# A change to a kernel

A Trainium2 kernel in Tile. Each change is traced through the code before it is run; then its result is given, and at the end why.

## The inputs

From the reference program:

~~~python
D_MODEL = 1024
BATCH = 1
SEQ = 1024
DEPTH = 1
D_MIX = D_MODEL
D_ATTN = D_MIX // 2
D_POOL = D_MIX - D_ATTN
HEAD_DIM = 64
N_Q_HEADS = D_ATTN // HEAD_DIM
N_KV_HEADS = 2
Q_PER_KV = N_Q_HEADS // N_KV_HEADS
D_KV = N_KV_HEADS * HEAD_DIM
WINDOW = 128
BLOCK = 128
N_BUCKETS = 32
MAX_DISTANCE = 128
POOL_WINDOWS = (2, 4, 8, 16)
N_POOL_GROUPS = len(POOL_WINDOWS)
POOL_GROUP = D_POOL // N_POOL_GROUPS
D_IN = 2 * D_ATTN + 2 * D_KV + 2 * D_POOL
EPS = 1e-6
NEG = -1e30
CHUNK = 64
N_PREV_CHUNKS = 8
BAND_CHUNKS = N_PREV_CHUNKS + 1
N_HEADS = 16
D_ATTN_2 = N_HEADS * HEAD_DIM
D_CONV = D_MODEL
CONV_WIDTH = 3
MAX_REL = 256
D_FF = 4 * D_MODEL
N_BRANCHES = 2
NEG_INF = -1e30
_drawn_inputs = setup_inputs
def setup_inputs(seed=0):
    out = dict(first_inputs(seed))
    for name, value in second_inputs(seed + 1).items():
        if name != "x":
            out[name + "_2"] = value
    return out
def setup_inputs(seed=0):
    import zlib
    import numpy as np
    out = dict(_drawn_inputs(seed))
    spreads = {}
    factors = {'attn_sink': 8.0,
     'q_norm_g_2': 8.0,
     'k_norm_g_2': 8.0,
     'rel_bias_2': 3.345,
     'conv_b_2': 7.381,
     'b_gate_2': 8.0}
    for name, (base, spread) in spreads.items():
        noise = np.random.default_rng([zlib.crc32(name.encode()), seed]).standard_normal(out[name].shape)
        drawn = base * np.exp(spread * noise) if base else spread * noise
        out[name] = __import__('jax').numpy.asarray(drawn.astype(out[name].dtype))
    for name, factor in factors.items():
        out[name] = (out[name] * factor).astype(out[name].dtype)
    return out
~~~

## The kernel

This version passes the check below. Parts that the changes do not touch are left out, as marked.

~~~python
import heapq
import math
from collections import deque
from contextlib import ExitStack
import numpy as np
import concourse.bass as bass
import concourse.tile as tile
from concourse import mybir
from concourse.masks import make_identity
F16 = mybir.dt.float16
F32 = mybir.dt.float32
AF = mybir.ActivationFunctionType
ALU = mybir.AluOpType
AX = mybir.AxisListType
P = 128
S = 1024
D = 1024
# ... lines 18 to 21 left out
SA = 16.0
SW = 256.0
SC = 128.0
IP = 1.0 / (SA * SW)
L1 = 512
L2 = 768
def pieces(n, step=512):
    return [(a, min(a + step, n)) for a in range(0, n, step)]
class Feeder:
    def __init__(self):
        self.q = deque()
        self.pace = 1e9
        self.acc = 0.0
# ... lines 35 to 42 left out
    def spread(self, window):
        self.pace = window / max(1, len(self.q))
    def flush(self):
        while self.q:
            self.q.popleft()()
        self.acc = 0.0
class Later:
    def __init__(self):
        self.q = []
        self.n = 0
        self.now = 0.0
    def after(self, ns, f):
        self.n += 1
        heapq.heappush(self.q, (self.now + ns, self.n, f))
# ... lines 57 to 60 left out
    def flush(self):
        while self.q:
            t, _, f = heapq.heappop(self.q)
            self.now = max(self.now, t)
            f()
def body(ctx, tc, ins, out):
    nc = tc.nc
    uid = [0]
    def nm(s):
        uid[0] += 1
        return f"{s}_{uid[0]}"
    def act(o, i, func=AF.Copy, **kw):
        return nc.scalar.activation(out=o, in_=i, func=func, **kw)
    def stt(o, a, s, b, op0=ALU.mult, op1=ALU.mult):
        return nc.vector.scalar_tensor_tensor(out=o, in0=a, scalar=s, in1=b, op0=op0, op1=op1)
    def vtt(o, a, b, op):
        return nc.vector.tensor_tensor(out=o, in0=a, in1=b, op=op)
    def ptt(o, a, b, op):
        return nc.gpsimd.tensor_tensor(out=o, in0=a, in1=b, op=op)
    def pts(o, a, s1, op0=ALU.mult, s2=None, op1=None):
        kw = dict(scalar2=s2, op1=op1) if op1 is not None else dict(scalar2=None)
        return nc.gpsimd.tensor_scalar(out=o, in0=a, scalar1=s1, op0=op0, **kw)
    ctx.enter_context(tc.manual_schedule())
    def pool(name, bufs=1, space=None, stack=ctx):
        kw = {} if space is None else dict(space=space)
        return stack.enter_context(tc.tile_pool(name=name, bufs=bufs, **kw))
    const = pool("const")
    wpool = pool("wts")
    xnp = pool("xnp")
# ... lines 90 to 92 left out
    def psg():
        return psum.tile([P, 512], F32, tag="g", name=nm("psg"), bufs=4)
    cur = {}
    def phase(stack, name, tw, tb, sw=0, sb=0):
        pl = pool("ps" + name, space=bass.MemoryType.PSUM, stack=stack)
        cur.update(pool=pl, t=(tw, tb), s=(sw, sb))
    def ps(kind):
        w, b = cur[kind]
        return cur["pool"].tile([P, w], F32, tag=kind, name=nm("ps" + kind), bufs=b)
    def pst():
        return ps("t")
    free = deque(range(16))
    owner = {}
    def salloc(shape, dt, name):
        if not free:
            raise RuntimeError(name + str([t.name for _, t in owner.values()]))
        i = free.popleft()
        t = slotp.tile(shape, dt, tag=f"sl{i}", name=nm(name))
        owner[id(t)] = (i, t)
        return t
    def sfree(*ts):
        for t in ts:
            i, _ = owner.pop(id(t))
            free.append(i)
    FA = Feeder()
    FB = Feeder()
    LT = Later()
    def tick(ns):
# ... lines 121 to 158 stand in the diff
        def dma(self):
            if not self.dq:
# ... lines 161 to 207 stand in the diff
        v = wview(w)
        pr = []
        for k in range(ks):
            wh, wl = v[0][:, k, c:c + P], v[1][:, k, c:c + P]
            pr += [(wh, a.rhs(0, k, half)), (wh, a.rhs(1, k, half)), (wl, a.rhs(0, k, half))]
        o = psg()
        gemm(o, pr)
        return o
    def tm(o, w, a, i, c=0, n=256, wn=256):
        v = wview(w, wn)
        pr = []
        for k in range(8):
# ... lines 220 to 231 stand in the diff
        wo_tiles[u] = salloc([P, 2, 2048], F16, "wo")
        return wo_tiles[u]
    unit_c(W1, 512)
    unit_c(W1, 768)
    unit_c(W1, 0)
    unit_c(W1, 1024)
    unit_c(W1, 256)
    unit_c(W1, 1280)
    unit_c(W1, 1536)
    unit_c(W1, 1792)
    unit_c(W1, 2048)
    for r in range(2):
        for c in range(2):
            unit_r(ins["w_out"][0], r * 512, c * 512, wo_dst)
# ... lines 246 to 268 stand in the diff
    make_identity(nc, ident)
    mhalf = const.tile([P, 8], F32, name="mhalf")
    nc.gpsimd.memset(mhalf, -0.5)
    def rstd_of(ssum, scale, name, mul=None):
        n = ssum.shape[-1]
        v = stats.tile([P, n], F32, tag=f"rs{n}", name=nm(name), bufs=4)
        pts(v, ssum, scale, ALU.mult, EPS, ALU.add)
        ptt(v, v, mhalf[:, 0:n], ALU.pow)
        if mul is not None:
            pts(v, v, mul)
        return v
    stats = pool("stats")
    small = {}
    def colload(name, src, n):
        t = const.tile([P, n], F32, name=name)
        nc.scalar.dma_start(out=t, in_=src)
        small[name] = t
        return t
    def norm_tile(sc, xt, g, dst, i, pre=None):
        junk = sc.tile([P, D], F32, tag="junk", name=nm("junk"), bufs=1)
        ss = stats.tile([P, 1], F32, tag="ss1", name=nm("ss"), bufs=4)
        act(junk, xt, AF.Square, accum_out=ss)
        r = rstd_of(ss, 1.0 / D, "rn")
        xn = xnp.tile([P, D], F32, tag="xn", name=nm("xn"), bufs=2)
        stt(xn, xt, r, g)
        def fin():
            t = pst()
# ... lines 296 to 303 stand in the diff
        nc.scalar.dma_start(out=t, in_=src.partition_broadcast(P))
        return t
    h = Act("h")
    with ExitStack() as st0:
        s0 = pool("s0", stack=st0)
        phase(st0, "0", 1024, 2)
        xts = []
        def xload(i):
            t = s0.tile([P, D], F32, tag="x", name=nm("x"), bufs=3)
            nc.sync.dma_start(out=t, in_=ins["x"][0, i * P:(i + 1) * P, :])
            return t
        xts = [xload(0)]
        gpre = bcast(s0, "gpre", ins["pre_norm_g"][0])
        ws.dma()
        ws.dma()
        xts.append(xload(1))
        xts.append(xload(2))
        negsink = const.tile([P, 8], F32, name="negsink")
# ... lines 322 to 328 stand in the diff
        pwst = s0.tile([P, 4, P], F32, name="pwst")
        nc.sync.dma_start(out=pwst, in_=ins["pool_w"][0].rearrange("g c d -> c g d"))
        oneh = s0.tile([32, L1], F32, name="oneh")
        nc.sync.dma_start(out=oneh, in_=ins["c_onehot"])
        rb1 = s0.tile([32, 8], F32, name="rb1")
        nc.sync.dma_start(out=rb1, in_=ins["rel_bias"])
        msk = s0.tile([8, L1], F32, name="msk")
        nc.sync.dma_start(out=msk, in_=ins["c_mask"].partition_broadcast(8))
        v2 = s0.tile([16, L2], F32, name="v2")
        nc.sync.dma_start(out=v2, in_=ins["c_rb2"])
        d1 = dram.tile([8, L1], F32, name="d1")
        d2 = dram.tile([16, L2], F32, name="d2")
        sk1 = dram.tile([8, P, L1 + 1], F32, name="sk1")
        sk2 = dram.tile([16, P, L2 + 1], F32, name="sk2")
        kk = salloc([P, 2, 2, S], F16, "kk")
        vv = salloc([P, 2, NT, P], F16, "vv")
        wkv = None
        fin = None
        vbank = []
        def v_tile(i):
            if i % 4 == 0:
                vbank.append(psg())
            o = vbank[-1]
            tm(o[:, (i % 4) * P:(i % 4 + 1) * P], wkv, h, i, c=128, n=128)
            if i % 4 == 3:
                b = i // 4
                split(vv[:, 0, b * 4:b * 4 + 4, :], vv[:, 1, b * 4:b * 4 + 4, :],
                      o.rearrange("p (i n) -> p i n", i=4), SA * IP)
        for i in range(NT + 2):
            nf = None
            if i < NT:
                nf = norm_tile(s0, xts[i], gpre, h, i)
                if i + 3 < NT:
                    xts.append(xload(i + 3))
            if fin is not None:
                fin()
            fin = nf
# ... lines 366 to 369 left out
            if i == 3:
# ... lines 371 to 376 left out
                v1 = s0.tile([8, L1], F32, name="v1")
# ... lines 378 to 384 left out
        pw = xnp.tile([P, 2, 4, P], F16, tag="xn", name="pw", bufs=2)
        split(pw[:, 0], pw[:, 1], pwst, SW)
        sk2_todo = deque(range(16))
        def sk2_step():
            if sk2_todo:
                hh = sk2_todo.popleft()
                nc.sync.dma_start(out=sk2[hh, :, 0:L2], in_=d2[hh].partition_broadcast(P))
    def toep(t, sk, hh, L, n):
        row = sk[hh].rearrange("a b -> (a b)")
        src = row[0:P * L].rearrange("(a b) -> a b", b=L)[:, 127:127 + n]
        nc.sync.dma_start(out=t, in_=src)
    x1d = dram.tile([S, D], F32, name="x1d")
    class Attn:
        def __init__(self, pools, blk):
            self.sc = pools
            self.blk = blk
            self.nk = 384 if blk == 1 else 640
            self.base = 1 if blk == 1 else 4
            self.ns = 4 if blk == 1 else 6
            self.last = None
            self.pend = deque()
            self.pv = deque()
            self.T = {}
            self.PT = {}
            self.todo = set()
            self.mask = {}
            self.bank = None
# ... lines 412 to 415 left out
            t = self.sc.tile([P, n], F32, tag="T", name=nm("T"), bufs=4)
# ... lines 417 to 439 left out
        def slot(self, it):
            self.norm_prev()
            if it is not None:
                hh, i, q, k, kl, rows = it["h"], it["i"], it["q"], it["k"], it["kl"], it["rows"]
# ... lines 444 to 447 left out
                c0 = (lo - (i - self.base)) * P
# ... lines 449 to 459 left out
            if it is not None:
                pt = self.sc.tile([P, 1 + self.nk], F32, tag="P", name=nm("P"), bufs=4)
                it["P"] = pt
                st = stats.tile([P, 2], F32, tag="st", name=nm("st"), bufs=6)
# ... lines 464 to 470 left out
                nc.vector.tensor_tensor_reduce(out=z, in0=pss[:, 0:n], in1=self.T[hh][:, c0:c0 + n],
                                               scale=-1.0 / SC, scalar=init, op0=ALU.add, op1=ALU.min,
# ... lines 473 to 486 left out
                nc.tensor.transpose(t[:, a * P:(a + 1) * P], it["P"][:, 1 + a * P:1 + (a + 1) * P], ident)
# ... lines 488 to 519 left out
        def flush(self):
            while self.last is not None or self.pend or self.pv:
                self.slot(None)
    with ExitStack() as st1:
        s1 = pool("s1", stack=st1)
        phase(st1, "1", 512, 2, 512, 2)
        mix = Act("mix")
        at = Attn(s1, 1)
# ... lines 528 to 532 left out
        for half in range(2):
# ... lines 534 to 541 left out
        def silu_unit(dst):
            w = ws.get()
            plan()
            for f in range(2):
                for half in range(2):
                    o = fm(w, f * P, h, half)
                    th = s1.tile([P, 512], F32, tag="th", name=nm("th"), bufs=1)
# ... lines 549 to 579 left out
        def push_attn(a, items):
            def step(it):
                def f():
                    if it["i"] == 1:
                        nh = it["h"] + 2
                        if nh < (8 if a.blk == 1 else 16):
                            a.load_T(nh)
                    a.slot(it)
                return f
# ... lines 589 to 607 left out
        def pool_group(u, gi, y):
            wdw = 2 << gi
            left, right = wdw // 2, wdw - 1 - wdw // 2
            steps = []
            lo, hi = 8, 8 + S
            src = u
            for lev in range(gi + 1):
                nxt = s1.tile([P, S + 16], F32, tag=f"pl{lev % 2}", name=nm("pl"), bufs=1)
# ... lines 616 to 621 left out
                src = nxt
            m = s1.tile([P, S + 16], F32, tag=f"pl{(gi + 1) % 2}", name=nm("plm"), bufs=1)
            def fin():
                ptt(src[:, 8:8 + left], src[:, 8:8 + left], edge[:, gi, 0:left], ALU.mult)
                if right:
                    ptt(src[:, 8 + S - right:8 + S], src[:, 8 + S - right:8 + S], edge[:, gi, 8:8 + right], ALU.mult)
                stt(m[:, 8:8 + S], src[:, 8:8 + S], 1.0 / wdw, u[:, 8:8 + S], ALU.mult, ALU.subtract)
            steps.append(fin)
            steps.append(lambda: split(y[:, 0, :], y[:, 1, :], m[:, 8:8 + S], SA))
            for j, f in enumerate(steps):
                LT.after(400 + 1300 * j, f)
        def pool_out(gi, y, sg):
            for half in range(2):
                o = psg()
                c = slice(half * 512, half * 512 + 512)
                gemm(o, [(pw[:, 0, gi, :], y[:, 0, c]), (pw[:, 0, gi, :], y[:, 1, c]), (pw[:, 1, gi, :], y[:, 0, c])])
                m = s1.tile([P, 512], F32, tag="m", name=nm("m"), bufs=1)
                stt(m, o, psc[:, gi:gi + 1], sg[:, c])
                act(mix.rhs(0, 4 + gi, half), m)
                vtt(mix.rhs(1, 4 + gi, half), m, mix.rhs(0, 4 + gi, half), ALU.subtract)
        ups = s1.tile([P, S + 16], F32, name="ups")
        nc.gpsimd.memset(ups[:, 0:8], 0.0)
        nc.gpsimd.memset(ups[:, 8 + S:16 + S], 0.0)
        ys = []
        sgps = []
        for pr in range(2):
            w = ws.get()
            plan()
            y = salloc([P, 2, 2, S], F16, f"y{pr}")
            ys.append(y)
            for f in range(2):
                gi = pr * 2 + f
                for half in range(2):
                    o = fm(w, f * P, h, half)
                    act(ups[:, 8 + half * 512:8 + half * 512 + 512], o, scale=IP)
                pool_group(ups, gi, y[:, f])
                for _ in range(4):
                    sk2_step()
        for pr in range(2):
            sgp = salloc([P, 2, S], F32, f"sgp{pr}")
            sgps.append(sgp)
            w = ws.get()
            if pr == 0:
                plan()
# ... lines 666 to 672 stand in the diff
                    th = s1.tile([P, 512], F32, tag="th", name=nm("th"), bufs=1)
                    act(th, o, AF.Tanh, scale=0.5 * IP)
                    stt(sgp[:, f, half * 512:half * 512 + 512], th, 1.0, o, ALU.add, ALU.mult)
                LT.after(2000, lambda gi=pr * 2 + f, y=ys[pr][:, f], sg=sgp[:, f, :]: pool_out(gi, y, sg))
        FB.flush()
        LT.flush()
        sfree(*ys, *sgps)
        h.free()
    h2 = Act("h2")
    with ExitStack() as st2:
        s2 = pool("s2", stack=st2)
        phase(st2, "2", 1024, 2)
        gpost = bcast(s2, "gpost", ins["post_norm_g"][0])
        pts(gpost, gpost, IP)
        gn1 = bcast(s2, "gn1", ins["norm1_g_2"])
        wo = [ws.get() for _ in range(4)]
        wov = [wview(t, 512) for t in wo]
        for i in range(NT):
            xt = s2.tile([P, D], F32, tag="xr", name=nm("xr"), bufs=2)
            nc.scalar.dma_start(out=xt, in_=ins["x"][0, i * P:(i + 1) * P, :])
            os = []
            sp = stats.tile([P, 2], F32, tag="sp", name=nm("sp"), bufs=2)
            x1 = s2.tile([P, D], F32, tag="x1", name=nm("x1"), bufs=2)
            for nh in range(2):
                pr = []
                for k in range(8):
                    v = wov[(k // 4) * 2 + nh]
                    wh, wl = v[0][:, k % 4, :], v[1][:, k % 4, :]
                    pr += [(mix.lhs(0, k, i), wh), (mix.lhs(0, k, i), wl), (mix.lhs(1, k, i), wh)]
                o = psg()
                gemm(o, pr)
                os.append(o)
                j = s2.tile([P, D], F32, tag="junk", name=nm("junk"), bufs=1)
                act(j[:, 0:512], o, AF.Square, accum_out=sp[:, nh:nh + 1])
            ss = stats.tile([P, 1], F32, tag="ssp", name=nm("ssp"), bufs=2)
            ptt(ss, sp[:, 0:1], sp[:, 1:2], ALU.add)
            r = rstd_of(ss, IP * IP / D, "rp")
# ... lines 710 to 718 left out
    yat = Act("yat")
    with ExitStack() as st3:
        s3 = pool("s3", stack=st3)
        phase(st3, "3", 1024, 1, 1024, 1)
        at = Attn(s3, 2)
# ... lines 724 to 726 left out
        def qk_unit(isq, dst, kl):
            w = ws.get()
            plan()
            for tp in range(4):
# ... lines 731 to 739 left out
                def scale(o=o, r=r, qn=qn):
# ... lines 741 to 743 left out
                def fin(tp=tp, qn=qn):
                    t_ = psg()
                    for t in range(2):
                        for p_ in range(2):
                            nc.tensor.transpose(t_[:, p_ * 256 + t * P:p_ * 256 + t * P + P],
                                                qn[:, t * 256 + p_ * P:t * 256 + p_ * P + P], ident)
                    tv = t_.rearrange("p (a n) -> p a n", a=2)
                    dv = dst.rearrange("p (a z) n -> p a z n", z=2)
                    c = slice(tp * 256, tp * 256 + 256)
                    g = gq if isq else gk
                    hs = [slice(0, 64), slice(64, 128)]
                    for z in range(2):
                        act(dv[hs[z], :, z, c], tv[hs[z]], scale=g[hs[z], :])
                    for z in range(2):
                        lo = dv[hs[1 - z], :, z, c] if isq else kl[hs[z], :, c]
                        stt(lo, tv[hs[z]], g[hs[z], :], dv[hs[z], :, z, c], ALU.mult, ALU.subtract)
                    if not isq:
                        for z in range(2):
                            nc.vector.tensor_copy(dv[hs[1 - z], :, z, c], dv[hs[z], :, z, c])
                LT.after(6200, fin)
        def v_unit(dst):
            w = ws.get()
            plan()
            for tp in range(4):
                o = psg()
                for t in range(2):
                    tm(o[:, t * 256:t * 256 + 256], w, h2, tp * 2 + t)
                ov = o.rearrange("p (t n) -> p t n", t=2)
                split(dst[:, 0, 2 * tp:2 * tp + 2, :], dst[:, 1, 2 * tp:2 * tp + 2, :], ov, SA * IP)
        def attn2_items(g, q, k, kl, v):
            items = []
            for pr in range(2):
                ha = g * 4 + pr * 2
                def evict(o, j, kt=g * 2 + pr):
                    split(yat.quarter(0, kt, j), yat.quarter(1, kt, j), o, SA / 256.0)
                for i in range(NT):
                    for z in range(2):
                        items.append(dict(h=ha + z, i=i, q=q[:, 2 * pr + z, :], k=k[:, 2 * pr + z, :], kl=kl[:, pr, :],
                                          rows=slice(z * 64, z * 64 + 64), b=z, pair=(ha, ha + 1),
# ... lines 783 to 785 left out
        bufs = None
        for g in range(4):
            q = salloc([P, 4, S], F16, "q")
            k = salloc([P, 4, S], F16, "k")
            kl = kls[:, g % 2]
            v = salloc([P, 2, NT, 256], F16, "v")
            qk_unit(True, q, None)
            qk_unit(False, k, kl)
            if g == 0:
                at.load_T(0)
                at.load_T(1)
            v_unit(v)
            LT.flush()
            FA.flush()
            if bufs is not None:
                sfree(*bufs)
            bufs = (q, k, v)
            push_attn(at, attn2_items(g, q, k, kl, v))
            if g == 3:
# ... lines 805 to 878 stand in the diff
        s6 = pool("s6", stack=st6)
        phase(ctx, "6", 1024, 2)
        gn2 = bcast(s6, "gn2", ins["norm2_g_2"])
        def out_unit(w, q, tp):
            o = psg()
            for t in range(2):
                tm(o[:, t * 256:t * 256 + 256], w, mrg, tp * 2 + t)
            c = slice(q * 256, q * 256 + 256)
            stt(x2[tp][:, :, c], o.rearrange("p (t n) -> p t n", t=2), IP, x2[tp][:, :, c], ALU.mult, ALU.add)
        for q in range(2):
            w = ws.get()
            plan()
            for tp in range(4):
                out_unit(w, q, tp)
        w, w_ = ws.get(), ws.get()
        for tp in range(4):
            out_unit(w, 2, tp)
            if tp == 3:
                plan()
            out_unit(w_, 3, tp)
            for t in range(2):
                LT.after(4000 + 1500 * t, norm_tile(s6, x2[tp][:, t, :], gn2, h3, tp * 2 + t))
        mrg.free()
    with ExitStack() as st7:
        s7 = pool("s7", stack=st7)
# ... lines 904 to 924 stand in the diff
                plan()
                v = wview(w, 512)
                c = slice(nh * 512, nh * 512 + 512)
                for i in range(NT):
                    o = psg()
                    pr = []
                    ii = slice(i * P, i * P + P)
                    for k in range(4):
                        pr += [(u.t[0][:, k, ii], v[0][:, k, :]), (u.t[0][:, k, ii], v[1][:, k, :]),
                               (u.t[1][:, k, ii], v[0][:, k, :])]
                    gemm(o, pr)
                    xs = x2[i // 2][:, i % 2, c]
                    stt(xs, o, 1.0 / (4.0 * SW), xs, ALU.mult, ALU.add)
                    if last:
# ... lines 939 to 950 stand in the diff
    m = np.arange(L1) - 255
    n = np.abs(m)
    nf = np.maximum(n, 1).astype(np.float32)
    large = 8 + (np.log(nf / np.float32(8)) / np.float32(math.log(16.0)) * np.float32(8)).astype(np.int32)
    large = np.minimum(large, 15)
    b = np.where(m > 0, 16, 0) + np.where(n < 8, n, large)
    oneh = (np.arange(32)[:, None] == b[None, :]).astype(np.float32)
    mask = np.where(n <= 128, 0.0, NEG).astype(np.float32)
    edge = np.ones((4, 16), np.float32)
    for gi, w in enumerate((2, 4, 8, 16)):
        left, right = w // 2, w - 1 - w // 2
        for t in range(left):
            edge[gi, t] = np.float32(w) / np.float32(t + right + 1)
        for e in range(right):
            t = S - right + e
            edge[gi, 8 + e] = np.float32(w) / np.float32(S - t + left)
    return oneh, mask, edge.reshape(-1)
_INS = ["x", "pre_norm_g", "w_in", "rel_bias", "attn_sink", "pool_w", "pool_scale", "w_out", "post_norm_g",
        "norm1_g_2", "w_in_2", "q_norm_g_2", "k_norm_g_2", "rel_bias_2", "conv_w_2", "conv_b_2", "w_attn_proj_2",
        "w_conv_proj_2", "w_gate_2", "b_gate_2", "w_out_2", "norm2_g_2", "w_up_2", "w_down_2"]
def arrays_of(inputs):
# ... lines 972 to 976 left out
    col = lambda n: a[f"in_{n}"].reshape(-1, P).T
# ... lines 978 to 981 left out
def build(nc, arrays):
    ins = {}
    for k, v in arrays.items():
        ins[k[3:]] = nc.dram_tensor(k, v.shape, mybir.dt.from_np(v.dtype), kind="ExternalInput").ap()
    out = nc.dram_tensor("out", (1, S, D), F32, kind="ExternalOutput").ap()
    with tile.TileContext(nc) as tc:
        with ExitStack() as ctx:
# ... lines 989 to 997 left out
~~~

## The check

Each version is built for the chip and then run in the instruction-level simulator with its race detector on. The run must end, and the outputs must be finite and agree with the reference within bounds. A version can fail by a data race, a semaphore race, a deadlock, NaN or inf, wrong values, a read of memory that it has not written, or a refusal by the build. The simulator fills memory that was never written with NaN and refuses most reads of bytes that still belong to an earlier tile. Tile gives a tile its slot at its first write; tiles of one tag take their slots in the order in which the code first writes them, while other ready work may be reordered; a deadlock over slots is found when the kernel is built.

## Change 1, to the kernel above

~~~diff
--- before.py
+++ after.py
@@ -121,38 +121,92 @@
         LT.tick(ns)
         FA.tick(ns)
         FB.tick(ns)
-    def gemm(o, prods):
+    def gemm(o, prods, start=True, stop=True):
         n = o.shape[-1]
         last = len(prods) - 1
         for j, (l, r) in enumerate(prods):
-            nc.tensor.matmul(o, l, r, start=(j == 0), stop=(j == last))
+            nc.tensor.matmul(o, l, r, start=(start and j == 0), stop=(stop and j == last))
             tick(n * 0.4225)
     def split(hi, lo, src, scale=1.0):
         act(hi, src, scale=scale)
         stt(lo, src, scale, hi, ALU.mult, ALU.subtract)
     class Act:
         def __init__(self, name):
-            self.t = [[salloc([P, 8, 512], F16, f"{name}{h}{f}") for f in range(2)] for h in range(2)]
+            self.t = [[salloc([P, 2, 4, 512], F16, f"{name}{k}{f}") for f in range(2)] for k in range(2)]
         def rhs(self, hl, k, half):
-            return self.t[hl][half][:, k, :]
+            return self.t[k // 4][half][:, hl, k % 4, :]
         def lhs(self, hl, k, i):
-            return self.t[hl][i // 4][:, k, (i % 4) * P:(i % 4 + 1) * P]
+            return self.t[k // 4][i // 4][:, hl, k % 4, (i % 4) * P:(i % 4 + 1) * P]
         def quarter(self, hl, k, j):
-            return self.t[hl][j // 2][:, k, (j % 2) * 256:(j % 2) * 256 + 256]
-        def tok(self, hl, i):
-            return self.t[hl][i // 4][:, :, (i % 4) * P:(i % 4 + 1) * P]
+            return self.t[k // 4][j // 2][:, hl, k % 4, (j % 2) * 256:(j % 2) * 256 + 256]
+        def tok(self, hl, i, kh):
+            return self.t[kh][i // 4][:, hl, :, (i % 4) * P:(i % 4 + 1) * P]
         def free(self):
-            sfree(*[x for r in self.t for x in r])
+            sfree(*[x for r in self.t for x in r if id(x) in owner])
+    class ActP:
+        def __init__(self, name):
+            self.name = name
+            self.t = {}
+        def at(self, k):
+            if k // 2 not in self.t:
+                self.t[k // 2] = salloc([P, 2, 2, S], F16, self.name)
+            return self.t[k // 2]
+        def rhs(self, hl, k, half):
+            return self.at(k)[:, k % 2, hl, half * 512:half * 512 + 512]
+        def lhs(self, hl, k, i):
+            return self.at(k)[:, k % 2, hl, i * P:(i + 1) * P]
+        def free(self):
+            sfree(*self.t.values())
+    def t_steps(h):
+        T = [salloc([P, 2, 4, 512], F16, f"T{j}") for j in range(4)]
+        B = {(k, f): h.t[k][f] for k in range(2) for f in range(2)}
+        def tmp(tag, dt=F32):
+            return spool.tile([P, 512], dt, tag=tag, name=nm(tag), bufs=1)
+        def one(c):
+            g = lambda k, f, hl: B[(k, f)][:, hl, c, :]
+            st = {}
+            def s1():
+                t1 = st["t1"] = tmp("u2")
+                e = tmp("e", F16)
+                vtt(t1, g(0, 1, 0), g(0, 0, 0), ALU.subtract)
+                vtt(e, g(0, 1, 1), g(0, 0, 1), ALU.subtract)
+                vtt(t1, t1, e, ALU.add)
+                split(T[0][:, 0, c, :], T[0][:, 1, c, :], t1)
+            def s2():
+                t2 = st["t2"] = tmp("u3")
+                vtt(t2, g(1, 1, 0), st["t1"], ALU.subtract)
+                vtt(t2, t2, g(1, 1, 1), ALU.add)
+                split(T[1][:, 0, c, :], T[1][:, 1, c, :], t2)
+            def s3():
+                t3 = tmp("c22")
+                e = tmp("e", F16)
+                vtt(t3, g(1, 1, 0), g(0, 1, 0), ALU.subtract)
+                vtt(e, g(1, 1, 1), g(0, 1, 1), ALU.subtract)
+                vtt(t3, t3, e, ALU.add)
+                split(T[2][:, 0, c, :], T[2][:, 1, c, :], t3)
+            def s4():
+                t4 = tmp("p1")
+                vtt(t4, st["t2"], g(1, 0, 0), ALU.subtract)
+                vtt(t4, t4, g(1, 0, 1), ALU.subtract)
+                split(T[3][:, 0, c, :], T[3][:, 1, c, :], t4)
+            return [s1, s2, s3, s4]
+        steps = [f for c in range(4) for f in one(c)]
+        ops = dict(B11=B[(0, 0)], B21=B[(1, 0)], B22=B[(1, 1)], T1=T[0], T2=T[1], T3=T[2], T4=T[3], T=T)
+        return ops, steps
     class Stream:
         def __init__(self):
             self.units = []
-            self.staged = deque()
+            self.staged = {}
             self.dq = deque()
+            self.steps = deque()
+            self.gen = 0
             self.ready = {}
             self.nxt = 0
-        def add(self, halves, dst=None):
+            self.extra = None
+            self.cnt = 0
+        def add(self, halves, dst=None, blocks=None):
             u = len(self.units)
-            self.units.append((halves, dst))
+            self.units.append((halves, dst, blocks))
             for h in range(2):
                 self.dq.append((u, h))
             return u
@@ -161,47 +215,100 @@
                 return
             u, h = self.dq.popleft()
             src, shape, _ = self.units[u][0][h]
-            st = wpool.tile([P, 1024], F32, tag="stage", name=nm("stg"), bufs=2)
+            self.cnt += 1
+            if self.extra is not None and self.cnt % 3 == 0:
+                st = self.extra.tile([P, 1024], F32, tag="stagex", name=nm("stg"), bufs=1)
+            else:
+                st = wpool.tile([P, 1024], F32, tag="stage", name=nm("stg"), bufs=2)
             v = st.rearrange("p (a b) -> p a b", a=shape[0])
             nc.sync.dma_start(out=v, in_=src)
-            self.staged.append((u, h, v))
-        def piece(self):
-            if not self.staged:
-                return
-            u, h, v = self.staged.popleft()
-            halves, dst = self.units[u]
-            if h == 0:
-                w = dst(u) if dst is not None else wpool.tile([P, 2, 2048], F16, tag="w", name=nm("w"), bufs=2)
-                self.ready[u] = w
-            w = self.ready[u]
-            view = halves[h][2]
-            split(view(w, 0), view(w, 1), v, SW)
-            self.dma()
+            self.staged[(u, h)] = v
+        def steps_of(self, u):
+            halves, dst, blocks = self.units[u]
+            if blocks is None:
+                def half(h):
+                    def f():
+                        if h == 0:
+                            self.ready[u] = dst(u) if dst is not None else wpool.tile(
+                                [P, 2, 2048], F16, tag="w", name=nm("w"), bufs=2)
+                        w, v, view = self.ready[u], self.staged.pop((u, h)), halves[h][2]
+                        split(view(w, 0), view(w, 1), v, SW)
+                        self.dma()
+                    return f
+                return [half(0), half(1)]
+            st = {}
+            def s0():
+                wa = wpool.tile([P, 2, 2048], F16, tag="w", name=nm("w"), bufs=2)
+                wb = self.extra.tile([P, 2, 1536], F16, tag="w3", name=nm("w3"), bufs=2)
+                va = wa.rearrange("p z (b k c) -> p z b k c", b=4, k=4)
+                vb = wb.rearrange("p z (b k c) -> p z b k c", b=3, k=4)
+                st["w"] = self.ready[u] = dict(A11=va[:, :, 0], A12=va[:, :, 1], A22=va[:, :, 2], S1=va[:, :, 3],
+                                               S2=vb[:, :, 0], S3=vb[:, :, 1], S4=vb[:, :, 2])
+                A = st["A"] = blocks(self.staged.pop((u, 0)), self.staged.pop((u, 1)))
+                for j in range(1, 5):
+                    st[f"S{j}"] = self.extra.tile([P, 4, P], F32, tag=f"S{j}", name=nm(f"S{j}"), bufs=1)
+                ptt(st["S1"], A["A21"], A["A22"], ALU.add)
+                ptt(st["S3"], A["A11"], A["A21"], ALU.subtract)
+                ptt(st["S2"], st["S1"], A["A11"], ALU.subtract)
+                ptt(st["S4"], A["A12"], st["S2"], ALU.subtract)
+                sp(A["A11"], "A11")
+            def sp(src, b):
+                split(st["w"][b][:, 0], st["w"][b][:, 1], src, SW)
+            def s1():
+                sp(st["A"]["A12"], "A12")
+                sp(st["A"]["A22"], "A22")
+                self.dma()
+                self.dma()
+            def s2():
+                sp(st["S1"], "S1")
+                sp(st["S3"], "S3")
+            def s3():
+                sp(st["S2"], "S2")
+                sp(st["S4"], "S4")
+            return [s0, s1, s2, s3]
+        def fill(self):
+            if not self.steps and self.gen < len(self.units):
+                u = self.gen
+                self.gen += 1
+                self.steps.extend((u, f) for f in self.steps_of(u))
+        def step(self):
+            self.fill()
+            if self.steps:
+                self.steps.popleft()[1]()
+        def pending(self, n):
+            c = len(self.steps)
+            for u in range(self.gen, min(self.gen + n, len(self.units))):
+                c += 2 if self.units[u][2] is None else 4
+            return c
         def get(self):
             FB.flush()
             u = self.nxt
             self.nxt += 1
-            while u not in self.ready or any(x[0] == u for x in self.staged):
-                self.piece()
+            while self.gen <= u or any(x == u for x, _ in self.steps):
+                self.step()
             return self.ready.pop(u)
     ws = Stream()
-    def unit_c(w, c0, dst=None):
+    def unit_c(w, c0, dst=None, seven=False):
         def half(h):
             src = w[h * 512:(h + 1) * 512, c0:c0 + 256].rearrange("(k p) c -> p k c", p=P)
             return src, (4, 256), lambda t, hl: t[:, hl, h * 1024:(h + 1) * 1024].rearrange("p (k c) -> p k c", k=4)
-        return ws.add([half(0), half(1)], dst)
+        def blocks(v0, v1):
+            return dict(A11=v0[:, :, 0:P], A21=v0[:, :, P:2 * P], A12=v1[:, :, 0:P], A22=v1[:, :, P:2 * P])
+        return ws.add([half(0), half(1)], dst, blocks if seven else None)
     def unit_r(w, r0, c0, dst=None):
         def half(h):
             a = r0 + h * 256
             src = w[a:a + 256, c0:c0 + 512].rearrange("(k p) c -> p k c", p=P)
             return src, (2, 512), lambda t, hl: t[:, hl, h * 1024:(h + 1) * 1024].rearrange("p (k c) -> p k c", k=2)
         return ws.add([half(0), half(1)], dst)
-    def unit_x(w, ca, cb):
+    def unit_x(w, ca, cb, seven=False):
         def half(h):
             c0 = (ca, cb)[h]
             src = w[:, c0:c0 + 128].rearrange("(k p) c -> p k c", p=P)
             return src, (8, 128), lambda t, hl: t[:, hl, :].rearrange("p (k c) -> p k c", k=8)[:, :, h * 128:(h + 1) * 128]
-        return ws.add([half(0), half(1)])
+        def blocks(v0, v1):
+            return dict(A11=v0[:, 0:4], A12=v0[:, 4:8], A21=v1[:, 0:4], A22=v1[:, 4:8])
+        return ws.add([half(0), half(1)], None, blocks if seven else None)
     def wview(w, n=256):
         return [w[:, hl, :].rearrange("p (k c) -> p k c", c=n) for hl in range(2)]
     def fm(w, c, a, half, ks=8):
@@ -220,12 +327,42 @@
             wh, wl = v[0][:, k, c:c + n], v[1][:, k, c:c + n]
             pr += [(a.lhs(0, k, i), wh), (a.lhs(0, k, i), wl), (a.lhs(1, k, i), wh)]
         gemm(o, pr)
+    def seven(w, H, cb):
+        def prods(a, b):
+            r = []
+            for k in range(4):
+                wh, wl = w[a][:, 0, k, :], w[a][:, 1, k, :]
+                hh, hl = H[b][:, 0, k, :], H[b][:, 1, k, :]
+                r += [(wh, hh), (wh, hl), (wl, hh)]
+            return r
+        def tmp(tag):
+            return spool.tile([P, 512], F32, tag=tag, name=nm(tag), bufs=1)
+        def mul(x, y):
+            o = psg()
+            gemm(o, prods(x, y))
+            return o
+        def add(o, x, y, op=ALU.add):
+            vtt(o, x, y, op)
+            return o
+        m1 = mul("A11", "B11")
+        p1 = tmp("p1")
+        act(p1, m1)
+        m6 = mul("S2", "T2")
+        u2 = add(tmp("u2"), m6, p1)
+        cb(0, 0, add(p1, mul("A12", "B21"), p1))
+        m7 = mul("S3", "T3")
+        u3 = add(tmp("u3"), m7, u2)
+        m5 = mul("S1", "T1")
+        cb(1, 1, add(tmp("c22"), m5, u3))
+        u4 = add(u2, m5, u2)
+        cb(1, 0, add(u3, u3, mul("A22", "T4"), ALU.subtract))
+        cb(0, 1, add(u4, mul("S4", "B22"), u4))
     UNIT = 2 * 2 * 24 * 216.0
-    def plan(n=2):
-        for _ in range(n):
-            FB.q.append(ws.piece)
+    def plan(n=1):
+        for _ in range(ws.pending(n)):
+            FB.q.append(ws.step)
         FB.acc = 0.0
-        FB.pace = UNIT * 0.9 / len(FB.q)
+        FB.pace = UNIT * 0.85 / max(1, len(FB.q))
     W1, W2 = ins["w_in"][0], ins["w_in_2"]
     wo_tiles = {}
     def wo_dst(u):
@@ -246,23 +383,28 @@
     for g in range(4):
         for b in range(3):
             unit_c(W2, b * 1024 + g * 256)
+    def conv_units(f, seven):
+        unit_x(W2, 4096 + f * P, 5120 + f * P, seven)
+        unit_x(W2, 4096 + (f + 1) * P, 5120 + (f + 1) * P, seven)
+        unit_c(W2, 3072 + f * P, None, seven)
+    conv_units(0, False)
     for f in range(0, 8, 2):
-        unit_x(W2, 4096 + f * P, 5120 + f * P)
-        unit_x(W2, 4096 + (f + 1) * P, 5120 + (f + 1) * P)
-        unit_c(W2, 3072 + f * P)
+        unit_c(ins["w_attn_proj_2"], f * P)
     for f in range(0, 8, 2):
-        unit_c(ins["w_gate_2"], f * P)
-        unit_c(ins["w_attn_proj_2"], f * P)
-        unit_c(ins["w_gate_2"], 1024 + f * P)
+        unit_c(ins["w_gate_2"], f * P, None, True)
+    for f in range(2, 8, 2):
+        conv_units(f, True)
+    for f in range(0, 8, 2):
+        unit_c(ins["w_gate_2"], 1024 + f * P, None, True)
         unit_c(ins["w_conv_proj_2"], f * P)
     for f in range(4):
         unit_c(ins["w_out_2"], f * 256)
-    unit_c(ins["w_up_2"], 0)
-    unit_c(ins["w_up_2"], 256)
+    for b in range(2):
+        unit_c(ins["w_up_2"], b * 256)
     for c in range(8):
         if c < 7:
-            unit_c(ins["w_up_2"], (c + 1) * 512)
-            unit_c(ins["w_up_2"], (c + 1) * 512 + 256)
+            for b in range(2):
+                unit_c(ins["w_up_2"], (c + 1) * 512 + b * 256, None, True)
         unit_r(ins["w_down_2"], c * 512, 0)
         unit_r(ins["w_down_2"], c * 512, 512)
     ident = const.tile([P, P], F32, name="ident")
@@ -296,8 +438,8 @@
             for k in range(8):
                 nc.tensor.transpose(t[:, k * P:(k + 1) * P], xn[:, k * P:(k + 1) * P], ident)
             tv = t.rearrange("p (k n) -> p k n", k=8)
-            act(dst.tok(0, i), tv, scale=SA)
-            stt(dst.tok(1, i), tv, SA, dst.tok(0, i), ALU.mult, ALU.subtract)
+            for kh in range(2):
+                split(dst.tok(0, i, kh), dst.tok(1, i, kh), tv[:, kh * 4:kh * 4 + 4, :], SA)
         return fin
     def bcast(sc, name, src):
         t = sc.tile([P, D], F32, name=name)
@@ -322,7 +464,7 @@
         nc.sync.dma_start(out=negsink, in_=ins["attn_sink"][0].partition_broadcast(P))
         cols = const.tile([P, 54], F32, name="cols")
         nc.sync.dma_start(out=cols, in_=ins["c_cols"])
-        psc, gq, gk, bg2, cb = cols[:, 0:4], cols[:, 4:5], cols[:, 5:6], cols[:, 6:22], cols[:, 22:30]
+        psc, gq, gk, bg2, cb_ = cols[:, 0:4], cols[:, 4:5], cols[:, 5:6], cols[:, 6:22], cols[:, 22:30]
         cw = cols[:, 30:54].rearrange("p (j f) -> p j f", j=3)
         edge = const.tile([P, 4, 16], F32, name="edge")
         nc.sync.dma_start(out=edge, in_=ins["c_edge"].rearrange("(g e) -> g e", g=4).partition_broadcast(P))
@@ -666,7 +808,7 @@
             else:
                 FA.flush()
                 sfree(q1, kk, vv, sga1)
-                plan(10)
+                plan(5)
             for f in range(2):
                 for half in range(2):
                     o = fm(w, f * P, h, half)
@@ -805,74 +947,115 @@
                 FA.q.append(at.flush)
             FA.spread((2.85 if g < 3 else 3.3) * UNIT)
         x3.close()
-        with ExitStack() as x4:
-            s4 = pool("s4", stack=x4)
-            ycv = Act("ycv")
-            for f0 in range(0, 8, 2):
-                ts_ = []
-                for f in (f0, f0 + 1):
-                    w = ws.get()
-                    plan()
-                    u = s4.tile([P, S + 2], F32, tag="u", name=nm("u"), bufs=1)
-                    nc.gpsimd.memset(u[:, 0:2], 0.0)
+        ycv = ActP("ycv")
+        def conv_pair(f0, pl, seven_=False):
+            ts_ = []
+            for f in (f0, f0 + 1):
+                w = ws.get()
+                plan()
+                u = pl.tile([P, S + 2], F32, tag="u", name=nm("u"), bufs=1)
+                nc.gpsimd.memset(u[:, 0:2], 0.0)
+                if seven_:
+                    st = {}
+                    def cb(i, j, c):
+                        if (i, j) == (1, 0):
+                            stt(u[:, 2:514], c, IP * IP, st[(0, 0)])
+                        elif (i, j) == (0, 1):
+                            stt(u[:, 514:1026], c, IP * IP, st[(1, 1)])
+                        else:
+                            st[(i, j)] = c
+                    seven(w, H2, cb)
+                else:
                     for half in range(2):
                         o = fm(w, 0, h2, half)
-                        cg = s4.tile([P, 512], F32, tag="cg", name=nm("cg"), bufs=1)
+                        cg = pl.tile([P, 512], F32, tag="cg", name=nm("cg"), bufs=1)
                         act(cg, o, scale=IP)
                         o = fm(w, P, h2, half)
                         stt(u[:, 2 + half * 512:2 + half * 512 + 512], o, IP, cg)
-                    t = xnp.tile([P, S], F32, tag="xn", name=nm("cv"), bufs=2)
-                    nc.vector.tensor_scalar(out=t, in0=u[:, 2:2 + S], scalar1=cw[:, 2, f:f + 1],
-                                            scalar2=cb[:, f:f + 1], op0=ALU.mult, op1=ALU.add)
-                    stt(t, u[:, 1:1 + S], cw[:, 1, f:f + 1], t, ALU.mult, ALU.add)
-                    stt(t, u[:, 0:S], cw[:, 0, f:f + 1], t, ALU.mult, ALU.add)
-                    ts_.append(t)
-                w = ws.get()
-                plan()
+                t = xnp.tile([P, S], F32, tag="xn", name=nm("cv"), bufs=2)
+                nc.vector.tensor_scalar(out=t, in0=u[:, 2:2 + S], scalar1=cw[:, 2, f:f + 1],
+                                        scalar2=cb_[:, f:f + 1], op0=ALU.mult, op1=ALU.add)
+                stt(t, u[:, 1:1 + S], cw[:, 1, f:f + 1], t, ALU.mult, ALU.add)
+                stt(t, u[:, 0:S], cw[:, 0, f:f + 1], t, ALU.mult, ALU.add)
+                ts_.append(t)
+            w = ws.get()
+            plan()
+            def fin(z, half, o):
+                c = slice(half * 512, half * 512 + 512)
+                stt(ts_[z][:, c], o, SA * IP, ts_[z][:, c])
+                act(ycv.rhs(0, f0 + z, half), ts_[z][:, c])
+                vtt(ycv.rhs(1, f0 + z, half), ts_[z][:, c], ycv.rhs(0, f0 + z, half), ALU.subtract)
+            if seven_:
+                seven(w, H2, fin)
+            else:
                 for z in range(2):
                     for half in range(2):
-                        o = fm(w, z * P, h2, half)
-                        c = slice(half * 512, half * 512 + 512)
-                        stt(ts_[z][:, c], o, SA * IP, ts_[z][:, c])
-                        act(ycv.rhs(0, f0 + z, half), ts_[z][:, c])
-                        vtt(ycv.rhs(1, f0 + z, half), ts_[z][:, c], ycv.rhs(0, f0 + z, half), ALU.subtract)
-                if f0 == 2:
-                    FA.flush()
+                        fin(z, half, fm(w, z * P, h2, half))
+        with ExitStack() as x4:
+            conv_pair(0, pool("s4", stack=x4))
+        FA.flush()
         sfree(*bufs)
         sfree(kls)
-    mrg = Act("mrg")
+    spool = pool("seven")
+    ws.extra = spool
+    ws.dma()
     with ExitStack() as st4:
         s5 = pool("s5", stack=st4)
+        H2, steps = t_steps(h2)
+        FA.q.extend(steps)
+        FA.spread(2.6 * UNIT)
+        tA = []
         for f0 in range(0, 8, 2):
-            th = [s5.tile([P, 4, 512], F32, tag=f"th{b}", name=nm("th"), bufs=1) for b in range(2)]
-            for b, src in ((0, yat), (1, ycv)):
-                w = ws.get()
-                plan()
-                for z in range(2):
-                    for half in range(2):
-                        o = fm(w, z * P, h2, half)
-                        act(th[b][:, 2 * z + half, :], o, AF.Tanh, bias=bg2[:, b * 8 + f0 + z:b * 8 + f0 + z + 1], scale=0.5 * IP)
-                if f0 == 6 and b == 1:
-                    h2.free()
-                w = ws.get()
-                plan()
-                for z in range(2):
-                    for half in range(2):
-                        o = fm(w, z * P, src, half)
-                        t = th[b][:, 2 * z + half, :]
-                        stt(t, t, 1.0, o, ALU.add, ALU.mult)
-                        if b == 1:
-                            m = s5.tile([P, 512], F32, tag="mg", name=nm("mg"), bufs=2)
-                            vtt(m, th[0][:, 2 * z + half, :], t, ALU.add)
-                            split(mrg.rhs(0, f0 + z, half), mrg.rhs(1, f0 + z, half), m, 0.5 * SA * IP)
-                if f0 == 6 and b == 0:
-                    yat.free()
-                if f0 == 6 and b == 0:
-                    x2 = []
-                    for j in range(4):
-                        t = salloc([P, 2, D], F32, "x2")
-                        nc.scalar.dma_start(out=t, in_=x1d[j * 256:(j + 1) * 256, :].rearrange("(t p) n -> p t n", p=P))
-                        x2.append(t)
+            w = ws.get()
+            plan()
+            if f0 == 6:
+                FA.flush()
+                sfree(h2.t[0][1])
+            ta = salloc([P, 2, S], F32, "tA")
+            tA.append(ta)
+            for z in range(2):
+                for half in range(2):
+                    o = fm(w, z * P, yat, half)
+                    act(ta[:, z, half * 512:half * 512 + 512], o)
+        yat.free()
+        def gate(b, f0, dst):
+            w = ws.get()
+            plan()
+            def cb(i, j, c):
+                bi = b * 8 + f0 + i
+                dst(i, j, lambda th: act(th, c, AF.Tanh, bias=bg2[:, bi:bi + 1], scale=0.5 * IP))
+            seven(w, H2, cb)
+        for f0 in range(0, 8, 2):
+            def dst(i, j, f, ta=tA[f0 // 2]):
+                th = s5.tile([P, 512], F32, tag="th", name=nm("th"), bufs=2)
+                f(th)
+                t = ta[:, i, j * 512:j * 512 + 512]
+                stt(t, th, 1.0, t, ALU.add, ALU.mult)
+            gate(0, f0, dst)
+        for f0 in range(2, 8, 2):
+            conv_pair(f0, s5, True)
+        mrg = ActP("mrg")
+        for f0 in range(0, 8, 2):
+            th = [xnp.tile([P, D], F32, tag="xn", name=nm("th"), bufs=2) for _ in range(2)]
+            gate(1, f0, lambda i, j, f: f(th[i][:, j * 512:j * 512 + 512]))
+            if f0 == 6:
+                sfree(h2.t[0][0], h2.t[1][0], h2.t[1][1], *H2["T"])
+                x2 = []
+                for j in range(4):
+                    t = salloc([P, 2, D], F32, "x2")
+                    nc.scalar.dma_start(out=t, in_=x1d[j * 256:(j + 1) * 256, :].rearrange("(t p) n -> p t n", p=P))
+                    x2.append(t)
+            w = ws.get()
+            plan()
+            for z in range(2):
+                for half in range(2):
+                    o = fm(w, z * P, ycv, half)
+                    c = slice(half * 512, half * 512 + 512)
+                    t = th[z][:, c]
+                    stt(t, t, 1.0, o, ALU.add, ALU.mult)
+                    vtt(t, tA[f0 // 2][:, z, c], t, ALU.add)
+                    split(mrg.rhs(0, f0 + z, half), mrg.rhs(1, f0 + z, half), t, 0.5 * SA * IP)
+            sfree(tA[f0 // 2])
         ycv.free()
     h3 = Act("h3")
     with ExitStack() as st6:
@@ -904,21 +1087,30 @@
         class U:
             def __init__(self):
                 self.t = [salloc([P, 4, S], F16, "u") for _ in range(2)]
-        def up_chunk(u):
+        H3, steps = t_steps(h3)
+        def begin():
+            FA.q.extend(steps)
+            FA.spread(1.3 * UNIT)
+        LT.after(10000, begin)
+        def up_chunk(u, seven_):
             for b in range(2):
                 w = ws.get()
                 plan()
-                for half in range(2):
-                    for z in range(2):
-                        o = fm(w, z * P, h3, half)
-                        r = s7.tile([P, 512], F32, tag="r", name=nm("r"), bufs=2)
-                        act(r, o, AF.Relu, scale=2.0 * IP)
-                        c = slice(half * 512, half * 512 + 512)
-                        uh, ul = u.t[0][:, 2 * b + z, c], u.t[1][:, 2 * b + z, c]
-                        act(uh, r, AF.Square)
-                        rr = s7.tile([P, 512], F32, tag="rr", name=nm("rr"), bufs=2)
-                        vtt(rr, r, r, ALU.mult)
-                        vtt(ul, rr, uh, ALU.subtract)
+                def fin(z, half, o):
+                    r = s7.tile([P, 512], F32, tag="r", name=nm("r"), bufs=2)
+                    act(r, o, AF.Relu, scale=2.0 * IP)
+                    c = slice(half * 512, half * 512 + 512)
+                    uh, ul = u.t[0][:, 2 * b + z, c], u.t[1][:, 2 * b + z, c]
+                    act(uh, r, AF.Square)
+                    rr = s7.tile([P, 512], F32, tag="rr", name=nm("rr"), bufs=2)
+                    vtt(rr, r, r, ALU.mult)
+                    vtt(ul, rr, uh, ALU.subtract)
+                if seven_:
+                    seven(w, H3, fin)
+                else:
+                    for half in range(2):
+                        for z in range(2):
+                            fin(z, half, fm(w, z * P, h3, half))
         def down_chunk(u, last):
             for nh in range(2):
                 w = ws.get()
@@ -939,12 +1131,14 @@
                         nc.sync.dma_start(out=out[i * P:(i + 1) * P, c], in_=xs)
             sfree(*u.t)
         prev = U()
-        up_chunk(prev)
+        up_chunk(prev, False)
+        FA.flush()
+        sfree(h3.t[0][1])
         for c in range(8):
             nxt = None
             if c < 7:
                 nxt = U()
-                up_chunk(nxt)
+                up_chunk(nxt, True)
             down_chunk(prev, c == 7)
             prev = nxt
 def _consts():
~~~

### Trace

1. The hunks in order.
- `gemm` gains `start`/`stop` defaults, with no effect on old callers.
- `Act` tiles go from `[P, 8, 512]` per hi/lo and half to `[P, 2, 4, 512]` per k-half and token half: 8192 bytes either way, four slots.
- `ActP` allocates one `[P, 2, 2, S]` slot per pair of k, at first use.
- `t_steps` makes four T tiles and 16 steps using tags u2, u3, c22, p1, e.
- `Stream` becomes steps, a `staged` dict, tag `stagex`, tags w3 and S1..S4.
- `unit_c`/`unit_x` give `blocks`.
- `seven` does seven products on `psg`, and `plan` counts steps.
- The unit order is rewritten.
- The norm `fin` splits per k-half; `cb` becomes `cb_`; `plan(10)` becomes `plan(5)`.
- The conv, gate, projection and up loops are rewritten, with slots freed at new points.

2. Is the seven-product algebra right? From `s0`: S1=A21+A22, S3=A11-A21, S2=S1-A11, S4=A12-S2. From `t_steps`: T1=B12-B11, T2=B22-T1, T3=B22-B12, T4=T2-B21. The outputs are:
- c00 = A11B11+A12B21.
- u2 = S2T2+A11B11 and u3 = u2+S3T3.
- c11 = u3+S1T1.
- c10 = u3-A22T4.
- c01 = u2+S1T1+S4B22.

Expanding c10: A11B11+S2T2+S3T3-A22T4 reduces to A21B11+A22B21. This is the Winograd form, so the signs hold.

3. Do the blocks match the indices? In `unit_c`, v0 holds contraction rows 0-511, so `A21=v0[:, :, P:2 * P]` is output block 1, k-half 0; A12 comes from v1. In `unit_x`, v0 is one column group with eight k, so `A12=v0[:, 4:8]`. B is `h.t[k][f]` with B12=(0,1) and B21=(1,0). Shapes: `va` is 4·4·128=2048, `vb` is 3·4·128=1536, and `w[a][:, 0, k, :]` is [P,128]. Consistent.

4. Does a callback keep a buffer that is then overwritten? p1 becomes c00 in place and nothing in `seven` writes it again. c22 has its own tile. u4 overwrites u2 only after u3 and c11 have used theirs. The conv callback stores c00 and c11, multiplies at (1,0) for half 0 and at (0,1) for half 1, with IP·IP as before (`cg` scale IP, then IP). Both halves of `u` are written before the taps read them, and `memset` fills the first two columns.

5. PSUM: with four `psg` buffers, the fifth product, m5, takes m1's slot, already read by `act(p1, m1)`. The sixth takes m6's, read by the u2 add. The seventh takes that of A12B21, read by the c00 add. Each vector add has one PSUM operand and one SBUF operand. The Trainium skill's PSUM page allows at most one tensor input from PSUM for VectorE; that is kept. The GpSimd adds read only staged SBUF and S tiles.

6. Temporaries shared by `t_steps` and `seven`: t1 (u2) lives from s1 to s2, and t2 (u3) from s2 to s4. Could a `seven` fall between? For h2, `FA.flush()` at f0 == 6 precedes the first gate. For h3, `begin` is due at 10000 ns, while `up_chunk(prev, False)` ticks 192 matmuls of about 216 ns, 41 µs; `FA.flush()` follows it. The last norm `fin`s are due at 4000 and 5500, before `begin`. The body of `LT.tick` is left out. No overlap.

7. Unit order against consumption: 9 W1, 4 w_out and 12 W2 units make 25. Then conv 3, attn_proj 4, gate 4, conv 9, then gate and conv_proj alternating 8, out 4. The code gets conv_pair(0), the tA loop, gate(0), conv pairs 2, 4, 6, then gate(1) with projection. The up/down order also agrees. The first seven-unit is index 32; `ws.extra = spool` is set with `gen` about 29, so `self.extra.tile` never meets None.

8. Slots of 16:
- During the last attention: h2 4, yat 4, kls 1, bufs 3, ycv 1 = 13; after the frees, 9.
- T brings 13, and tA for f0 0, 2, 4 brings 16. At f0=6 `sfree(h2.t[0][1])` gives 15, then the fourth tA 16.
- `yat.free()` gives 12, and ycv grows to 4 tiles: 15.
- Each mrg pair makes 16, then tA frees to 15. At f0=6, seven are freed (8), x2 makes 12, mrg 13, tA 12.
- After `ycv.free()`, 8; h3 12; after mrg, 8. T 12, U 14, B12 freed 13, next U 15.

It never runs out. B12 is in no product of `seven`, and it is freed only after the flush that emits its readers.

9. Staging rotation. Each half step issues one load. At the added `ws.dma()`, 29 units have likely been stepped, so cnt was 60 and the new load is 61: 61 % 3 is 1, tag `stage`, bufs 2, while 59 and 60 are still unread. Is this a deadlock? Load 61 needs the slot of 59, released by the splits in unit 29's half(0). Those need load 59, earlier on the sync queue, and a w slot from matmuls already written. Nothing they need is behind 61 on sync; x2 goes by `nc.scalar`. Load 62 likewise waits for 60, loaded earlier. Load 63 takes `stagex`, and from there any three outstanding loads hold one `stagex` and two `stage`. It is a delay, not a cycle.

10. For a seven-unit, s0 and s1 hold both halves; the last readers are the A12 and A22 splits, just before the two `self.dma()`. S1..S4 (bufs 1) are read in s2/s3 before the next s0. w3 has two buffers and at most two seven-units are live. In `w, w_ = ws.get(), ws.get()` the second steps its unit inside `get`, into the slot of a finished unit.

11. Space with s5 open:
- slots 131072, stage 8192, w 16384, xn 8192: 163840.
- stagex 4096, w3 12288, S 8192, temporaries 8192, e 1024: 33792.
- s5: th 4096, u 4104.
- Named constants about 1048, stats about 1 KB.

The sum is near 207.9 thousand bytes against about 212,800. s6 and s7 are 8192 each, about the same as s5. Pool lines 90 to 92 are left out, but it fits on what is printed.

12. Numbers: T and S are formed in fp32 from hi plus lo and split again, so about 22 bits survive. The fp16 `e` rounds only the low parts. Magnitudes stay a few times 16·h or 256·w, inside fp16. `ta` keeps the raw projection, and mrg keeps `0.5 * SA * IP`.

13. x2 loads on the ACT queue wait for the freed h2/T slots. Their readers are matmuls whose PSUM releases come from ACT and DVE work written earlier, so no cycle arises. `xn` pairs (ts_, th) are fully read before the next pair is written.

14. Weighing: no certain fault appears. The riskiest access is stage load 61 into an unread two-slot tag, closed by `self.staged.pop((u, h))` with its `split`, which depend only on earlier loads. Some doubt remains over that build-time slot wait and the narrow space. The forecast is a pass.

Verdict before the run: it passes the check (chance of passing: 77 in 100).

### Result

The version passed the check.

## Why change 1 passed

A near version read memory that it had not written, or went out of bounds:

~~~text
RuntimeError: Attempt to read data for sbuf tensor h301_2205_14333 (id: 1474) accessed memory that's potentially conflicting with
  - T2_1748_10879 (line 110, 
~~~

From that version to this one:

~~~diff
--- before.py
+++ after.py
@@ -1089,6 +1089,8 @@
                 self.t = [salloc([P, 4, S], F16, "u") for _ in range(2)]
         H3, steps = t_steps(h3)
-        FA.q.extend(steps)
-        FA.spread(1.8 * UNIT)
+        def begin():
+            FA.q.extend(steps)
+            FA.spread(1.3 * UNIT)
+        LT.after(10000, begin)
         def up_chunk(u, seven_):
             for b in range(2):
~~~

The easiest place to break is the tail of `h3`. The final loop queues `norm_tile(s6, x2[tp][:, t, :], gn2, h3, tp * 2 + t)` through `LT.after(4000 + 1500 * t, ...)`. No matmul is written between tp == 3 and `t_steps(h3)`, so the writes of token tiles 6 and 7 are still queued. They fill columns 256:512 of the half-1 blocks.

The near version put `steps` on `FA` at once, at 1.8 · 20736 / 16, about 2333 ns per step. Its first step could be emitted before 4000 ns, and `s1` reads `g(0, 1, 0)`, the block named `h301`. The message names that tile against `T2`. By the first-in, first-out `free` queue, `h301` takes the slot that the freed h2-side `T2` held before, so the pair is this read against `T2`'s old bytes. Rules on stale bytes come from the check and message, the order from the code.

`LT.after(10000, begin)` holds the steps back: the heap pops 4000 and 5500 before 10000. The first `up_chunk` also keeps half 0 first: 48 matmuls of 216.32 ns, about 10383 ns, come before it reads half 1. `FA.flush()` then emits all remaining T steps before any `seven(w, H3, fin)`.

On a chip. No chip run of this version is shown, and a pass in the simulator leaves that open.

The trace in hindsight. The forecast was right. Step 6 decided it: "The last norm `fin`s are due at 4000 and 5500, before `begin`." It asked only about shared temporaries, so the read of an unwritten `h3` block was closed in passing. Step 14 ranked stage load 61 as riskiest instead.

Step 13 is false in "Their readers are matmuls": the h2 blocks are also read by `vtt` in `t_steps`, though those are written before the free, so its conclusion stands. Its "freed h2/T slots" is also inexact: by the order of the `free` queue the first `x2` tile takes the slot of `tA[2]`, whose last readers are vector adds, the other three take h2 slots, and none takes a T slot. Step 12 is false in saying that S is formed from hi plus lo: `s0` adds and subtracts the staged fp32 weight blocks, and only T is formed from hi and lo parts. The slot counts, the 207.9 thousand bytes and load 61 recount correctly. The pass settles the slot-wait doubt of step 9 and the space doubt of step 11. Steps 6 and 11 leaned on left-out lines, the `tick` body and the pools.

To carry over. When queued work on one feeder reads a tile that delayed callbacks on another queue still write, compare due times from the last matmul written and check that every writer is emitted before the first reader.
